# A change to a kernel

A Trainium2 kernel in raw Bass. Each change is traced through the code before it is run; then its result is given, and at the end why.

## The inputs

From the reference program:

~~~python
D_MODEL = 1024
BATCH = 1
SEQ = 256
DEPTH = 2
MIX_W = D_MODEL // 4
N_BRANCH = 4
CHUNK = 64
EPS = 1e-6
ROPE_BASE = 10000.0
CONV_K = 4
RET_HEADS = 4
RET_DK = MIX_W // RET_HEADS
RET_DV = MIX_W // RET_HEADS
SSD_HEADS = 4
SSD_P = MIX_W // SSD_HEADS
SSD_N = 128
SSD_GROUPS = 2
SSD_CONV_CH = MIX_W + 2 * SSD_GROUPS * SSD_N
GLA_HEADS = 4
GLA_DK = MIX_W // (2 * GLA_HEADS)
GLA_DV = MIX_W // GLA_HEADS
GLA_RANK = 16
GLA_TAU = 16.0
ML_HEADS = 4
ML_DK = MIX_W // ML_HEADS
ML_DV = MIX_W // ML_HEADS
D_FF = 2816
N_EXPERTS = 8
TOP_K = 2
EXPERT_FF = 2816
IN_SIZES = (
    MIX_W, MIX_W, MIX_W, MIX_W,
    MIX_W, SSD_CONV_CH, SSD_HEADS,
    GLA_HEADS * GLA_DK, GLA_HEADS * GLA_DK, MIX_W, MIX_W, GLA_RANK,
    2 * MIX_W, MIX_W, MIX_W, ML_HEADS, ML_HEADS,
    N_BRANCH * D_MODEL,
)
IN_COLS = sum(IN_SIZES)
Q_BLOCK = 128
NEG_INF = -1e30
MLA_HEADS = 8
QK_NOPE = 64
QK_ROPE = 32
V_HEAD = 64
Q_LORA = 256
KV_LORA = 128
ROPE_THETA = 10000.0
POOL_GROUPS = 4
def setup_inputs(seed=0):
    out = dict(first_inputs(seed))
    for name, value in second_inputs(seed + 1).items():
        if name != "x":
            out[name + "_2"] = value
    return out
def setup_inputs(seed=0):
    import zlib
    import numpy as np
    out = dict(_drawn_inputs(seed))
    spreads = {}
    factors = {'ret_norm_g': 4.864,
     'gla_norm_g': 2.789,
     'ml_conv_b': 3.07,
     'ml_b_i': 64.0,
     'ml_norm_g': 8.0,
     'g_cq_2': 5.71,
     'g_ckv_2': 3.471}
    for name, (base, spread) in spreads.items():
        noise = np.random.default_rng([zlib.crc32(name.encode()), seed]).standard_normal(out[name].shape)
        drawn = base * np.exp(spread * noise) if base else spread * noise
        out[name] = jnp.asarray(drawn.astype(out[name].dtype))
    for name, factor in factors.items():
        out[name] = (out[name] * factor).astype(out[name].dtype)
    return out
~~~

## The kernel

This version passes the check below. Parts that the changes do not touch are left out, as marked.

~~~python
import numpy as np
from contextlib import ExitStack
import concourse.bass as bass
from concourse import mybir
F32 = mybir.dt.float32
F32R = mybir.dt.float32r
I32 = mybir.dt.int32
U32 = mybir.dt.uint32
ALU = mybir.AluOpType
ACT = mybir.ActivationFunctionType
AX = mybir.AxisListType
P = 128
T = 2
S = T * P
D = 1024
# ... lines 16 to 18 left out
MW = 256
NBR = 4
# ... lines 21 to 94 left out
        at[k] = (off, off + v.shape[1])
        off += v.shape[1]
        cols.append(np.asarray(v, np.float32))
    return np.ascontiguousarray(np.concatenate(cols, 1)), at
def mask_rows():
    early = np.arange(S) % P < BLOCKED
    block = np.arange(S)[None, :] // P == np.arange(T)[:, None]
    q = np.broadcast_to((block & early)[:, None, :], (T, AH, S))
    k = np.broadcast_to(np.where(block & ~early, NEG, 0.0)[:, None, :], (T, AH, S))
    return np.ascontiguousarray(np.stack([q, k]).reshape(2, T, AH * S).astype(np.float32))
CHUNKS1 = [
    (SZ, 512, [("ch", ((SX, 128), (SX + 128, 128))), ("tok", 0, SZ, 256), ("tok", 1, SZ, 256)]),
    (SB, 512, [("ch", ((SB, 128), (SB + 128, 128))), ("ch", ((SC, 128), (SC + 128, 128)))]),
    (GR, 528, [("ch", ((MQ, 128), (MQ + 128, 128))), ("ch", ((GA, RANK),)), ("tok", 0, GR, 256), ("tok", 1, GR, 256)]),
    (MK, 512, [("ch", ((MK, 128), (MK + 128, 128))), ("tok", 0, MV, 256), ("tok", 1, MV, 256)]),
    (MO, 264, [("tok", 0, MO, 264), ("tok", 1, MO, 264)]),
    (SDT, 516, [("ch", ((GQ, 128), (GK, 128))), ("tok2", 0), ("tok2", 1)]),
    (RQ, 512, [("tok", 0, RQ, 512), ("tok", 1, RQ, 512)]),
    (RV, 512, [("tok", 0, RV, 512), ("tok", 1, RV, 512)]),
]
CHUNKS2 = [
    (CQ, 416, [("tok", 0, CQ, 416), ("tok", 1, CQ, 416)]),
    (PI, 512, [("tok", 0, PI, 512), ("tok", 1, PI, 512)]),
    (SV, 512, [("tok", 0, SV, 256), ("tok", 1, SV, 256), ("ch", ((CB, 128), (CB + 128, 128)))]),
    (CC, 512, [("ch", ((CC, 128), (CC + 128, 128))), ("ch", ((CX, 128), (CX + 128, 128)))]),
]
BR_ORDER2 = (3, 1, 2, 0)
BR_ORDER = (1, 3, 0, 2)
def bank_jobs1():
# ... lines 124 to 132 stand in the diff
def bank_jobs2():
    gate = lambda b, *ns: [("gate", b, n // 2, n % 2) for n in ns]
    merge = lambda b: [("merge", b, h, i) for h in range(2) for i in range(T)]
# ... lines 136 to 143 stand in the diff
def split_items1():
    items = [("proj", 6), ("proj", 7)]
    items += [("gate", b, h) for b in range(NBR) for h in range(2)]
    return items + [("wout", h) for h in range(2)]
def split_items2():
    items = [("proj", 1)]
    items += [("gate", b, h) for b in range(NBR) for h in range(2)]
    return items + [("wout", h) for h in range(2)]
class Pieces:
    def __init__(self):
        self.n, self.maker, self.of = 0, [], {}
    def add(self, key, count, maker):
        for q in range(count):
            self.of[key + (q,)] = self.n
            self.maker.append(maker)
            self.n += 1
    def nth(self, m):
        return self.maker[:m + 1].count(self.maker[m])
class Banks:
    def __init__(self, jobs, fill_base, act_base, dve_base, layer):
        self.jobs = jobs
        self.by = ["dve" if j[0] in ("merge", "wout") or (j[0] == "turn" and 4 <= j[1] < 8) else "act" for j in jobs]
        n_act, n_dve = self.by.count("act"), self.by.count("dve")
        self.fill0 = fill_base + layer * len(jobs)
        self.act0 = act_base + layer * n_act
        self.dve0 = dve_base + layer * n_dve
        self.end = (self.fill0 + len(jobs), self.act0 + n_act, self.dve0 + n_dve)
        self.index = {j: n for n, j in enumerate(jobs)}
    def filled(self, job):
# ... lines 173 to 177 left out
def build(nc, a, out):
# ... lines 179 to 184 left out
    with ctx:
# ... lines 186 to 199 left out
        gates = sb("gates", [P, 2, T, D])
# ... lines 201 to 241 left out
        ident, tri, ones, after = const("ident"), const("tri"), const("ones"), const("after")
# ... lines 243 to 247 left out
        g1 = gates[:, 1].rearrange("p t d -> p (t d)")
# ... lines 249 to 258 left out
        hs, hr = small[:, 4:12], small[:, 12:20]
# ... lines 260 to 264 left out
        g0 = gates[:, 0].rearrange("p t d -> p (t d)")
# ... lines 266 to 304 left out
        up_v = gates[:, 1, 0, 0:AH * VH]
# ... lines 306 to 308 left out
        y_sgu = u_gla[:, :, 0:MW]
# ... lines 310 to 367 left out
        for L in range(2):
            BK.append(Banks(bank_jobs1(), *base, 0))
            base = BK[-1].end
        for L in range(2):
# ... lines 372 to 374 left out
        MIX, FFN = [0] * 4, [0] * 3
        for L in range(4):
# ... lines 377 to 447 left out
        for L in range(2):
# ... lines 449 to 458 left out
            def branch_item(b):
                add_item((L, "branch", b), ring_slot(), [by_k(a["w_branch"][L, BR_ORDER[b]], 0, D)],
                         (filled, B.filled(("merge", b, 1, 1))))
            gate_items(0); gate_items(1); branch_item(0); gate_items(2); branch_item(1); gate_items(3)
            s = ring_slot()
            add_item((L, "branch", 2), s, [by_k(a["w_branch"][L, BR_ORDER[2]], 0, D), (second_half_view, a["w_branch"][L, BR_ORDER[3]].rearrange(
                "(k p) n -> p k n", p=P))], (filled, B.filled(("merge", 3, 1, 1))))
# ... lines 466 to 472 left out
        for l in range(2):
# ... lines 474 to 485 left out
            def branch2(b):
                w = a["w_br_" + "abcd"[BR_ORDER2[b]] + "_2"][l]
                add_item((L, "branch", b), ring_slot(), [by_k(w, 0, D)], (filled, B.filled(("merge", b, 1, 1))))
# ... lines 489 to 506 left out
        for l in range(2):
# ... lines 508 to 510 left out
            GAINS += [(gates[:, 1, k], ffn_gain_in[k], 16 * (l + 1), None) for k in range(2)]
# ... lines 512 to 644 left out
        def _(pe):
# ... lines 646 to 650 left out
            def open_bank(B, job):
                n = B.index[job]
                if n >= 4:
                    who, v = B.emptied(B.jobs[n - 4])
# ... lines 655 to 715 left out
                            ins = split_product(bank[:], hT_hi[:, k, it], hT_lo(k)[:, it], m, slice(kk * 512, (kk + 1) * 512),
                                                k == 0, k == KD - 1)
                        if q == 3:
                            ins.then_inc(filled, 1)
                        elif i == T - 1:
                            ins.then_inc(w_used, 1)
            def split_jobs(L, key, qs):
                B = BK[L]
                for q in qs:
                    m = PC.of[(L,) + key + (q,)]
                    if q == 0:
                        for i in range(T):
                            open_bank(B, key + (i,))
                    pe.wait_ge(*low_done(m))
                    for i in range(T):
                        it = slice(i * P, (i + 1) * P)
                        bank = pb[B.index[key + (i,)] % 4]
                        for kk in range(2):
                            k = 2 * q + kk
                            ins = split_product(bank[:], hT_hi[:, k, it], hT_lo(k)[:, it], m, slice(kk * 512, (kk + 1) * 512),
                                                k == 0, k == KD - 1)
                        if q == 3:
                            ins.then_inc(filled, 3 if L < 2 and key == ("wout", 1) and i == T - 1 else 1)
                    if q < 3:
                        ins.then_inc(w_used, 1)
            def chunk(L, c):
                lo, n, js = CHUNKS1[c]
                w = weights((L, "proj", c))
                for j, spec in enumerate(js):
# ... lines 745 to 761 stand in the diff
                            ins = mm(bank[:], yT[:, b % 2, kk, i * P:(i + 1) * P], w[:, kk, h * 512:(h + 1) * 512],
                                     start=kk == 0, stop=kk == 1)
                        ins.then_inc(filled, 1)
            def score_head(bank, kT, qT):
                mm(bank[:, 0:S], kT[:, 0:P], qT, start=True, stop=True)
                return mm(bank[:, S:S + P], kT[:, P:S], qT[:, P:S], start=True, stop=True)
            def weigh_values(banks, v, w=64):
                for i in range(T):
                    for h in range(NH):
                        parts = [(0, i * P)] + ([(1, S)] if i else [])
                        for n, (j, at) in enumerate(parts):
                            ins = mm(banks[i][:, h * w:(h + 1) * w], probs[:, h, at:at + P], v(j, h),
                                     start=n == 0, stop=n == len(parts) - 1)
                ins.then_inc(pv_mm, 1)
            def mixers(L):
                B = BK[L]
                acted(B, ("proj", 2, 1))
                if L:
                    pe.wait_ge(gla_put, 5 * L)
                for i in range(T):
                    ins = mm(mb[0][:, i * P:(i + 1) * P], ch_in[0:RANK, 12, i * P:(i + 1) * P], alpha_w[:, L, :],
                             start=True, stop=True)
                ins.then_inc(alpha_mm, 1)
                pe.wait_ge(hT_mix_split, 4 * L + 4)
                split_jobs(L, ("proj", 6), range(4))
                split_jobs(L, ("proj", 7), range(4))
                pe.wait_ge(soft_ready, L + 1)
                for i in range(T):
                    for j in range(i + 1):
# ... lines 791 to 824 left out
                pe.wait_ge(probs_ready, 3 * L + 1)
                weigh_values(mb[2:4], lambda j, h: xdt[:, j, h * 64:(h + 1) * 64])
                gate(L, 1, 0, 0)
                pe.wait_ge(o_read, 4 * L + 1)
                for h in range(NH):
                    m = mb[h]
                    mt = mrow_all[:, 1]
                    mm(m[:, 0:P], head_sel[:, h], mt[:, 0:P], start=True, stop=False)
                    mm(m[:, 0:P], ident, const("bigmask"), start=False, stop=True)
                    mm(m[:, P:S], head_sel[:, h], mt[:, P:S], start=True, stop=True)
                    mm(m[:, S:S + P], head_sel[:, h], mt[:, P:S], start=True, stop=False)
                    ins = mm(m[:, S:S + P], ident, const("bigmask"), start=False, stop=True)
                    if h == 0:
                        for i in range(T):
                            ins = mm(m[:, 384 + 4 * i:388 + 4 * i], mt[:, i * P:(i + 1) * P], ident[:, 0:NH], start=True, stop=True)
                    ins.then_inc(mbc_mm, 1)
                gate(L, 1, 0, 1)
                pe.wait_ge(ml_arg, 4 * (L + 1))
                pe.wait_ge(conv_ready, 2 * L + 2)
                for h in range(NH):
                    r = 64 * (h % 2)
                    ins = score_head(mb[h], conv[r:r + 64, 8 + h // 2, :], conv[r:r + 64, 6 + h // 2, :])
                ins.then_inc(scores_mm, 1)
                gate(L, 1, 1, 0)
                pe.wait_ge(probs_ready, 3 * L + 2)
                weigh_values(mb[0:2], lambda j, h: u_ml[:, j, h * (ML_V + 1):(h + 1) * (ML_V + 1)], ML_V + 1)
                pe.wait_ge(rot_ready, L + 1)
                for n in range(4):
                    for i in range(T):
# ... lines 854 to 859 stand in the diff
                pe.wait_ge(o_read, 4 * L + 2)
                for h in range(NH):
                    r = 64 * (h % 2)
                    ins = score_head(mb[h], ret_qk[r:r + 64, 2 + h // 2, :], ret_qk[r:r + 64, h // 2, :])
                ins.then_inc(scores_mm, 1)
                gate(L, 2, 0, 0)
                gate(L, 2, 0, 1)
# ... lines 867 to 872 stand in the diff
                for rnd in range(5):
                    if rnd in (0, 2):
                        pe.wait_ge(gla_kq, 2 * L + rnd // 2 + 1)
                    if rnd:
                        pe.wait_ge(gla_put, 5 * L + rnd)
                    for h in range(NH):
                        r = slice(32 * h, 32 * h + 32)
                        if rnd < 4:
                            for s_ in range(2):
                                lev = 2 * rnd + s_
                                for i in range(T):
                                    t_ = slice(i * P, (i + 1) * P)
                                    kk, qq = (gla_k[r, lev % 4, t_], gla_q[r, lev % 4, t_]) if lev < 7 else (
                                        ch_in[r, 11, t_], ch_in[r, 10, t_])
                                    ins = mm(mb[h][:, s_ * S + i * P:s_ * S + (i + 1) * P], kk, qq, start=True, stop=True,
                                             tile_position=(32 * h, 0))
                        else:
# ... lines 890 to 900 stand in the diff
                    g = u * NF + c
                    if c:
                        for i in range(T):
                            pe.wait_ge(h_ready, T * g - T + i + 1)
                        for kk in range(2):
                            for i in range(T):
                                ins = turn(mb[2][:, kk * S + i * P:kk * S + (i + 1) * P], fh[:, i, kk * P:(kk + 1) * P], ident)
                        ins.then_inc(ht_mm, 1)
                    if c == NF:
                        pe.wait_ge(ht_ready, g)
                        for i in range(T):
                            it = slice(i * P, (i + 1) * P)
                            for kk in range(2):
                                m = FFN[u] + pieces(NF) + kk
                                if i == 0:
                                    pe.wait_ge(*low_done(m))
                                for h in range(2):
                                    ins = split_product(pb[2 * i + h][:], fhT_hi[:, kk, it], fhT_lo[:, kk, it], m,
                                                        slice(h * 512, (h + 1) * 512), False, kk == 1)
                                if i == T - 1:
                                    ins.then_inc(w_used, 1)
                                elif kk == 1:
                                    ins.then_inc(tile_down, 1)
                        continue
                    for n, (pc, q) in enumerate(PIECE_LIST):
                        if pc != c:
                            continue
                        if u == 0 and c == 0 and q == 1:
# ... lines 929 to 1019 left out
            def gate2(L, b, *ns):
                for n in ns:
                    gate(L, b, n // 2, n % 2)
# ... lines 1023 to 1027 left out
            def merge2(L, b, src, n_k):
                w = weights((L, "branch", b))[:, 0:n_k * D].rearrange("p (k n) -> p k n", k=n_k)
                for h in range(2):
                    for i in range(T):
                        bank = open_bank(BK[L], ("merge", b, h, i))
# ... lines 1033 to 1036 left out
            def y_turn(L, b, n, src):
                job = ("yturn", b, n)
                bank = open_bank(BK[L], job)
                for kk in range(2):
                    for i in range(T):
                        ins = turn(bank[:, kk * S + i * P:kk * S + (i + 1) * P], src[:, i, (2 * n + kk) * P:(2 * n + kk + 1) * P], ident)
                ins.then_inc(filled, 1)
# ... lines 1044 to 1066 left out
            def mixers2(l):
# ... lines 1068 to 1103 left out
                gate2(L, 0, 0, 1)
# ... lines 1105 to 1116 left out
                gate2(L, 0, 2)
# ... lines 1118 to 1120 left out
                gate2(L, 0, 3)
                pe.wait_ge(qn_ready, l + 1)
                pe.wait_ge(kn_ready, l + 1)
                for i in range(T):
                    for k in range(2):
                        mm(mb[0][:, i * S:(i + 1) * S], cqT[:, k, i * P:(i + 1) * P], w_qr[:, k], start=k == 0, stop=k == 1)
                    ins = mm(mb[1 + i][:], ckvT[:, i * P:(i + 1) * P], w_v, start=True, stop=True)
                ins.then_inc(qrv_mm, 1)
                pe.wait_ge(vn_ready, l + 1)
                for i in range(T):
                    for g in range(4):
                        ins = mm(mb[3][:, i * MW + g * 64:i * MW + (g + 1) * 64], sgu_wT[:, g], sgu_v[:, i, g * 64:(g + 1) * 64],
                                 start=True, stop=True)
                ins.then_inc(sgu_mm, 1)
                gate2(L, 1, 0, 1)
                pe.wait_ge(q_rot_ready, l + 1)
                for kk in range(2):
                    for i in range(T):
                        ins = turn(mb[0][:, kk * S + i * P:kk * S + (i + 1) * P], q_rot[:, i, kk * P:(kk + 1) * P], ident)
                ins.then_inc(qrT_mm, 1)
                pe.wait_ge(convT_ready, l + 1)
                merge2(L, 0, convT, 2)
                gate2(L, 1, 2)
                pe.wait_ge(qrT_ready, l + 1)
                pe.wait_ge(y_sgu_ready, l + 1)
                pe.wait_ge(mask_in, 32 * (l + 1))
                scores2(l, 0)
                gate2(L, 1, 3)
                merge2(L, 1, poolT, 2)
                turn_probs(l, 0)
                gate2(L, 2, 0)
                att_values(l, 0)
# ... lines 1153 to 1169 stand in the diff
            for L in range(2):
                B = BK[L]
                turn_jobs(B, 0, xn, lambda i: (xn_ready, 4 * L + i + 1))
                for k in range(4):
                    acted(B, ("turn", k))
                chunk(L, 0)
                if L == 0:
                    pe.wait_ge(params_in, PARAMS_ALL)
                    pe.wait_ge(tables_in, 16)
                    turn(mb[0][:, 0:P], rows, ident).then_inc(rows_turned, 1)
                for c in range(1, 6):
                    chunk(L, c)
                if L == 0:
                    pe.wait_ge(perch_ready, 1)
                mixers(L)
                turn_jobs(B, 4, merged, lambda i: (merged_ready, L + 1))
                acted(B, ("turn", 7))
                split_jobs(L, ("wout", 0), range(4))
                split_jobs(L, ("wout", 1), range(2))
                turn_half(L, 0)
                split_jobs(L, ("wout", 1), range(2, 4))
                if L == 0:
                    ffn(0)
                else:
                    turn_half(L, 1)
                    for k in range(4):
                        acted(B, ("turn", 8 + k))
                    experts()
            for l in range(2):
# ... lines 1199 to 1218 left out
        def _(act):
            f = nc.scalar.activation
            def square_sums(n, ready):
                if n:
                    act.wait_ge(xn_ready, T * n)
                for i in range(T):
                    act.wait_ge(*ready(i))
                    f(gates[:, 0, i, :], x[:, i, :], ACT.Square, accum_out=ssq[:, i:i + 1]).then_inc(squares, 1)
            def bank_square(h, i, bank, ready):
                act.wait_ge(*ready)
                ins = f(gates[:, 0, i, h * 512:(h + 1) * 512], bank[:], ACT.Square, accum_out=ssq_half[:, 2 * h + i:2 * h + i + 1])
# ... lines 1230 to 1293 left out
            def high_to(m):
                high_parts(made[0], m)
                made[0] = m
# ... lines 1297 to 1306 left out
            def gate(L, b, h):
                B = BK[L]
                if b >= 2:
                    act.wait_ge(dve_emptied, B.emptied(("merge", b - 2, 1, 1))[1])
                for i in range(T):
                    job = ("gate", b, h, i)
                    empty(B, job, (gates[:, b % 2, i, h * 512:(h + 1) * 512], pb[B.index[job] % 4][:], ACT.Sigmoid, 1.0))
            def yturned(L, b):
                job = ("yturn", b)
                B = BK[L]
                empty(B, job, (yT[:, b % 2].rearrange("p k s -> p (k s)"), pb[B.index[job] % 4][:], ACT.Copy, 1.0))
            def mixers(L):
                M = MIX[L]
# ... lines 1320 to 1326 left out
                high_to(M + 2)
                proj(L, 5)
                high_to(M + 4)
                act.wait_ge(sp_abs, L + 1)
                f(sp_tmp[1], sp_tmp[0], ACT.Exp, scale=-1.0).then_inc(sp_exp, 1)
                high_to(M + 6)
                proj(L, 6)
                high_to(M + 8)
                high_to(M + 10)
                proj(L, 7)
                act.wait_ge(cums_mm, L + 1)
                f(gT[:], mb[0][:, 0:S], ACT.Copy, scale=-1.0 / 16.0).then_inc(g_ready, 1)
                high_to(M + 14)
                for h in range(NH):
                    act.wait_ge(seg_mm, 4 * L + h + 1)
                    if L and h == 0:
                        act.wait_ge(pv_mm, 4 * L)
                    f(probs[:, h, :], mb[h][:, 0:384], ACT.Exp).then_inc(seg_exp, 1)
                high_to(M + 16)
                gate(L, 0, 0)
                high_to(M + 18)
                gate(L, 0, 1)
                high_to(M + 20)
                act.wait_ge(pv_mm, 4 * L + 1)
                for h in range(NH):
                    act.wait_ge(ml_arg, 4 * L + h + 1)
                    f(probs[:, h, :], probs[:, h, :], ACT.Exp, scale=-1.0).then_inc(ml_exp, 1)
                act.wait_ge(negm_ready, L + 1)
                f(em, negm, ACT.Exp).then_inc(em_ready, 1)
                high_to(M + 22)
                gate(L, 1, 0)
                high_to(M + 24)
                act.wait_ge(qkt_mm, L + 1)
                for n in range(2):
# ... lines 1361 to 1384 stand in the diff
                for c in range(NF + 1):
                    g = u * NF + c
                    if c:
                        high_to(F + min(pieces(c) + 3, ALL_PIECES))
                        act.wait_ge(ht_mm, g)
                        f(fhT_hi[:].rearrange("p k s -> p (k s)"), mb[2][:], ACT.Copy).then_inc(ht_hi, 1)
                    if c < NF:
                        high_to(F + pieces(c + 1) + 1)
                        if c == 0:
                            act.wait_ge(rstd_ready, u + 1)
                        for i in range(T):
                            if i == 0:
                                act.wait_ge(gu_mm, g + 1)
                            else:
                                act.wait_ge(*place_used(F + pieces(c) + GU_PIECES - 1))
                            if g:
                                act.wait_ge(h_ready, T * (g - 1) + i + 1)
                            f(fsg[:, i, :], mb[i][:, 0:FC], ACT.Silu, scale=rstd[:, i:i + 1]).then_inc(silu_done, 1)
            def experts():
                act.wait_ge(ex_arg, 1)
                f(ex, ex, ACT.Exp).then_inc(ex_ready, 1)
                n_pass = passes(act)
                with act.Fori(0, n_pass) as t:
                    def high_parts(lo, hi):
                        for n in range(lo, hi):
                            c, q = PIECE_LIST[n]
                            if n == pieces(c):
                                act.wait_ge(e_arrived[c % NSLOT], e_landed(t, c))
                            act.wait_ge(e_used, t * ALL_PIECES + place_free(n) + NPIECE)
# ... lines 1414 to 1452 left out
            def mixers2(l):
                L = 2 + l
                B = BK[L]
                M = MIX[L]
# ... lines 1457 to 1464 left out
                high_to(M + 6)
                evac2(L, 3)
                f(kT[NOPE:NOPE + ROPE], mb[2][0:ROPE, S:2 * S].unsqueeze(1).to_broadcast([ROPE, AH, S]), ACT.Copy).then_inc(latT_ready, 1)
                high_to(M + 8)
# ... lines 1469 to 1473 left out
                high_to(M + 10)
# ... lines 1475 to 1478 left out
                    ins = f(qT[0:NOPE, h:h + 3:2], mb[n // 2][r:r + NOPE, :].rearrange("p (h s) -> p h s", h=2), ACT.Copy)
                ins.then_inc(qn_ready, 1)
                high_to(M + 12)
                act.wait_ge(kn_mm, l + 1)
                for n in range(4):
                    h, r = 4 * (n // 2) + n % 2, NOPE * (n % 2)
                    ins = f(kT[0:NOPE, h:h + 3:2], mb[2 + n // 2][r:r + NOPE, :].rearrange("p (h s) -> p h s", h=2), ACT.Copy)
                ins.then_inc(kn_ready, 1)
                high_to(M + 14)
                gate(L, 0, 1)
                act.wait_ge(qrv_mm, l + 1)
                f(q_rope[:].rearrange("p t n -> p (t n)"), mb[0][:], ACT.Copy)
                for i in range(T):
                    ins = f(v_tok[:, i], mb[1 + i][:], ACT.Copy)
                ins.then_inc(qrv_ready, 1)
                high_to(M + 18)
                gate(L, 1, 0)
                act.wait_ge(qrT_mm, l + 1)
                for hh in range(4):
                    ins = f(qT[NOPE:NOPE + ROPE, hh:AH:4], mb[0][32 * hh:32 * hh + 32, :].rearrange("p (g s) -> p g s", g=2), ACT.Copy)
                ins.then_inc(qrT_ready, 1)
                high_to(M + 20)
                att_exps(l, 0)
                high_to(M + 22)
                gate(L, 1, 1)
                high_to(M + 26)
                gate(L, 2, 0)
                high_to(M + 28)
# ... lines 1507 to 1523 stand in the diff
            for L in range(2):
                square_sums(2 * L, lambda i: (x_in[i], 16) if L == 0 else (x_ready, i + 1))
                turned(BK[L], 0)
                proj(L, 0)
                if L == 0:
                    act.wait_ge(params_in, PARAMS_ALL)
                    f(ea[:], bc[:, :, 4:8], ACT.Exp).then_inc(ea_ready, 1)
                proj(L, 1)
                proj(L, 2)
                mixers(L)
                merged_turned(L)
                high_to(MIX[L] + 48)
                added = lambda i: (dve_emptied, BK[L].emptied(("wout", 1, i))[1])
                if L == 0:
                    high_to(FFN[0] + 2)
                    turned_early(L, hT_hi)
                    high_to(FFN[0] + NPIECE)
                    turned(BK[L], 8, hT_hi, (2, 3))
                    square_sums(1, added)
                    ffn(0)
                else:
                    turned_early(L, hT)
                    square_sums(3, added)
                    turned(BK[L], 8, hT, (2, 3))
                    experts()
                    act.wait_ge(moe_mm, 1)
                    square_sums(4, lambda i: (x_ready, T + i + 1))
                    for i in range(T):
                        act.wait_ge(xn_ready, T * 4 + i + 1)
                        f(gates[:, 1, i, :], xn[:, i, :], ACT.Square, accum_out=ssq_gained[:, i:i + 1]).then_inc(squares, 1)
# ... lines 1554 to 1576 left out
        def _(v):
# ... lines 1578 to 1646 left out
                link(tt(s1, z, t2, ALU.mult))
                link(tt(s2, s1, s1, ALU.mult))
                link(ts(q, s2, 1.0 / 15.0, None, ALU.mult))
                for d in (13, 11, 9, 7, 5, 3):
                    link(stt(out=q, in0=q, scalar=1.0 / d, in1=s2, op0=ALU.add, op1=ALU.mult))
                link(stt(out=q, in0=q, scalar=1.0, in1=s1, op0=ALU.add, op1=ALU.mult))
                link(ts(X, X, 0.0, None, ALU.max))
                stt(out=X, in0=q, scalar=2.0, in1=X, op0=ALU.mult, op1=ALU.add).then_inc(soft_ready, 1)
                v.wait_ge(soft_ready, L + 1)
            def head_norm(L, b, branch, act_gate, whole):
                n = 1 if whole else NH
                w = MW // n
                sq = scratch[:].rearrange("p (t n) -> p t n", t=T)
                link(tt(sq, y[:], y[:], ALU.mult))
                ss, rr = hs[:, 0:T * n], hr[:, 0:T * n]
                link(nc.vector.tensor_reduce(ss, scratch[:].rearrange("p (g w) -> p g w", w=w), AX.X, ALU.add))
                link(ts(ss, ss, 1.0 / w, EPS, ALU.mult, ALU.add))
                rsqrt(rr, ss)
                yv = y[:].rearrange("p t (h w) -> p (t h) w", h=n)
                link(tt(yv, yv, rr.unsqueeze(2).to_broadcast([P, T * n, w]), ALU.mult))
                v.wait_ge(ygain_in, 64 * (L + 1))
                gb = ygain[:, branch * MW:(branch + 1) * MW].unsqueeze(1).to_broadcast([P, T, MW])
                if act_gate is not None:
                    link(tt(y[:], y[:], gb, ALU.mult))
                    tt(y[:], y[:], act_gate, ALU.mult).then_inc(y_ready, 1)
                else:
                    tt(y[:], y[:], gb, ALU.mult).then_inc(y_ready, 1)
                v.wait_ge(y_ready, 4 * L + b + 1)
            def take_y(L, b):
# ... lines 1676 to 1684 stand in the diff
                        g = gates[:, b % 2, i, h * 512:(h + 1) * 512]
                        m = merged[:, i, h * 512:(h + 1) * 512]
                        acted(B, ("gate", b, h, i))
                        v.wait_ge(filled, B.filled(job))
                        if b == 0:
                            tt(m, bank[:], g, ALU.mult).then_inc(dve_emptied, 1)
                        else:
                            tt(g, bank[:], g, ALU.mult).then_inc(dve_emptied, 1)
                        v.wait_ge(dve_emptied, B.emptied(job)[1])
                        if b:
                            ins = tt(m, m, g, ALU.add)
                            if (b, h, i) == (3, 1, 1):
                                ins.then_inc(merged_ready, 1)
                            else:
                                link(ins)
            def gla_levels(L, half):
                if half:
                    v.wait_ge(gla_mm, 5 * L + 2)
                for n in range(4):
                    b = 1 << (4 * half + n)
                    g = gT[:].rearrange("p (m s b) -> p m s b", s=2, b=b)
                    e = gla_e[:, n].rearrange("p (m s b) -> p m s b", s=2, b=b)
                    ref = g[:, :, 0, b - 1:b].to_broadcast([P, S // (2 * b), b])
                    tt(e[:, :, 0], ref, g[:, :, 0], ALU.subtract)
                    ins = tt(e[:, :, 1], g[:, :, 1], ref, ALU.subtract)
                ins.then_inc(gla_arg, 1)
                v.wait_ge(gla_exp, 2 * L + half + 1)
                tt(gla_k, gla_e, ch_in[:, 11:12].to_broadcast([P, 4, S]), ALU.mult)
                tt(gla_q, gla_e, ch_in[:, 10:11].to_broadcast([P, 4, S]), ALU.mult).then_inc(gla_kq, 1)
            def gla_put_levels(L, rnd):
                v.wait_ge(gla_mm, 5 * L + rnd + 1)
                for h in range(NH):
                    if rnd == 4:
# ... lines 1718 to 1720 left out
                    for s_ in range(2):
                        src = mb[h][:, s_ * S:(s_ + 1) * S].rearrange("p (a i) -> p a i", i=P)
                        msk = levmask[:, 2 * rnd + s_].bitcast(U32).unsqueeze(1).to_broadcast([P, T, P])
# ... lines 1724 to 1727 left out
                v.wait_ge(gla_put, 5 * L + rnd + 1)
            def mixers(L):
# ... lines 1730 to 1808 left out
                link(stt(out=den, in0=den, scalar=-1.0, in1=den, op0=ALU.mult, op1=ALU.max))
                link(tt(den, den, em, ALU.max))
                link(nc.vector.reciprocal(rden, den))
                for i in range(T):
                    ins = tt(y[:, i].rearrange("p (h w) -> p h w", h=NH), mb[i][:, 0:ML_O].rearrange("p (h w) -> p h w", h=NH)[:, :, 0:ML_V],
                             rden[:, 4 * i:4 * i + 4].unsqueeze(2).to_broadcast([P, NH, 64]), ALU.mult)
                ins.then_inc(o_read, 1)
                v.wait_ge(o_read, 4 * L + 2)
                head_norm(L, 1, 3, u_ml[:, :, ML_O:ML_O + MW], False)
                merge(L, 0)
                v.wait_ge(scores_mm, 3 * L + 3)
                v.wait_ge(pv_mm, 4 * L + 2)
                for h in range(NH):
                    tt(probs[:, h, 0:S], mb[h][:, 0:S], retdecay[:, h, 0:S], ALU.mult)
                    ins = tt(probs[:, h, S:384], mb[h][:, S:384], retdecay[:, h, 0:P], ALU.mult)
                ins.then_inc(probs_ready, 1)
                gla_levels(L, 0)
                take_y(L, 2)
                for i in range(T):
                    ins = cp(y[:, i], mb[i][:, 0:MW])
                ins.then_inc(o_read, 1)
                v.wait_ge(o_read, 4 * L + 3)
                head_norm(L, 2, 0, u_ret[:, :, 768:1024], False)
                merge(L, 1)
                v.wait_ge(pv_mm, 4 * L + 3)
                link(nc.vector.memset(probs[:].rearrange("p h n -> p (h n)"), 0.0))
                gla_put_levels(L, 0)
                gla_put_levels(L, 1)
                gla_levels(L, 1)
# ... lines 1838 to 1850 stand in the diff
                for i in range(T):
                    ins = stt(out=src[:, i, cols], in0=src[:, i, cols], scalar=r[:, i:i + 1], in1=ygain[:, gcol:gcol + w],
                              op0=ALU.mult, op1=ALU.mult)
                return ins
            def rope(dst, src, c_, s_, n):
                for i in range(T):
                    sv = src(i)
                    pc = c_[:, i, 0:n * ROPE].rearrange("p (g h c) -> p g h c", g=n, h=2)
                    ps_ = s_[:, i, 0:n * ROPE].rearrange("p (g h c) -> p g h c", g=n, h=2)
                    for h in range(2):
                        tt(pc[:, :, h], sv[:, :, h], cos2[:, i].unsqueeze(1).to_broadcast([P, n, ROPE // 2]), ALU.mult)
                        link(tt(ps_[:, :, h], sv[:, :, h], sin2[:, i].unsqueeze(1).to_broadcast([P, n, ROPE // 2]), ALU.mult))
                    d = dst(i)
                    tt(d[:, :, 0], pc[:, :, 0], ps_[:, :, 1], ALU.subtract)
                    ins = tt(d[:, :, 1], pc[:, :, 1], ps_[:, :, 0], ALU.add)
                return ins
            def row_factors(n, u):
                v.wait_ge(squares, T * (n + 1))
                link(ts(r_in, ssq, 1.0 / D, EPS, ALU.mult, ALU.add))
                rsqrt(rstd, r_in, (rstd_ready, u + 1))
            def post_mixers(n, L):
                B = BK[L]
                g, g_next = gains_landed(n), gains_landed(n + 1)
                cols = [slice(h * 512, (h + 1) * 512) for h in range(2)]
                bank = lambda h, i: pb[B.index[("wout", h, i)] % 4][:]
                for i in range(T):
                    v.wait_ge(half_squares, n - 6 + i + 1)
                    link(tt(merged[:, i, cols[0]], bank(0, i), g[:, cols[0]], ALU.mult))
                for i in range(T):
# ... lines 1880 to 1934 left out
            def merge2(L, b):
                B = BK[L]
                for h in range(2):
                    for i in range(T):
                        job = ("merge", b, h, i)
                        bank = pb[B.index[job] % 4]
                        g = gates[:, b % 2, i, h * 512:(h + 1) * 512]
# ... lines 1942 to 1974 left out
            def mixers2(l):
# ... lines 1976 to 2022 left out
                for i in range(T):
                    for g in range(4):
                        o = 100 + 12 * l + 8 + g
                        cs = slice(g * 64, (g + 1) * 64)
                        ins = stt(out=y_sgu[:, i, cs], in0=mb[3][:, i * MW + g * 64:i * MW + (g + 1) * 64], scalar=perch[:, o:o + 1],
# ... lines 2028 to 2274 left out
~~~

## The check

Each version is built for the chip and then run in the instruction-level simulator with its race detector on. The run must end, and the outputs must be finite and agree with the reference within bounds. A version can fail by a data race, a semaphore race, a deadlock, NaN or inf, wrong values, a read of memory that it has not written, or a refusal by the build. The simulator fills memory that was never written with NaN and refuses most reads of bytes that still belong to an earlier tile.

## Change 1, to the kernel above

~~~diff
--- before.py
+++ after.py
@@ -124,9 +124,14 @@
     jobs = [("turn", k) for k in range(4)]
     for c, (_, _, js) in enumerate(CHUNKS1):
         jobs += [("proj", c, j) for j in range(len(js))]
-    gates = lambda b: [("gate", b, h, i) for h in range(2) for i in range(T)]
-    merge = lambda b: [("yturn", b)] + [("merge", b, h, i) for h in range(2) for i in range(T)]
-    jobs += gates(0) + gates(1) + merge(0) + gates(2) + merge(1) + gates(3) + merge(2) + merge(3)
+    gate = lambda b, h: [("gate", b, h, i) for i in range(T)]
+    merge = lambda b, h: [("merge", b, h, i) for i in range(T)]
+    jobs += gate(0, 0) + gate(0, 1)
+    for b in range(1, NBR):
+        jobs += gate(b, 0) + [("yturn", b - 1)]
+        if b < NBR - 1:
+            jobs += gate(b, 1) + merge(b - 1, 0) + merge(b - 1, 1)
+    jobs += merge(2, 0) + gate(3, 1) + merge(2, 1) + [("yturn", 3)] + merge(3, 0) + merge(3, 1)
     jobs += [("turn", 4 + k) for k in range(4)] + [("wout", h, i) for h in range(2) for i in range(T)]
     jobs += [("turn", 8 + k) for k in range(4)]
     return jobs
@@ -136,8 +141,9 @@
     jobs = [("turn", k) for k in range(4)]
     for c, (_, _, js) in enumerate(CHUNKS2):
         jobs += [("proj", c, j) for j in range(len(js))]
-    jobs += gate(0, 0, 1, 2, 3) + gate(1, 0, 1) + merge(0) + gate(1, 2, 3) + merge(1) + gate(2, 0, 1, 2, 3)
-    jobs += [("yturn", 2, 0)] + merge(2) + gate(3, 0, 1, 2, 3) + [("yturn", 3, 0), ("yturn", 3, 1)] + merge(3)
+    jobs += gate(0, 0, 1, 2, 3) + gate(1, 0, 1) + merge(0) + gate(1, 2, 3) + merge(1)
+    jobs += gate(2, 0, 1) + [("yturn", 2, 0)] + gate(2, 2, 3) + merge(2)
+    jobs += gate(3, 0, 1) + [("yturn", 3, 0), ("yturn", 3, 1)] + gate(3, 2, 3) + merge(3)
     jobs += [("turn", 4 + k) for k in range(4)] + [("wout", h, i) for h in range(2) for i in range(T)]
     jobs += [("turn", 8 + k) for k in range(4)]
     return jobs
@@ -745,17 +751,18 @@
                     proj_job(BK[L], ("proj", c, j), w, lo, n, spec)
             def gate(L, b, h, half):
                 split_jobs(L, ("gate", b, h), (2 * half, 2 * half + 1))
-            def merge(L, b):
+            def y_turned(L, b):
                 bank = open_bank(BK[L], ("yturn", b))
                 pe.wait_ge(y_ready, 4 * L + b + 1)
                 for kk in range(2):
                     for i in range(T):
                         ins = turn(bank[:, kk * S + i * P:kk * S + (i + 1) * P], y[:, i, kk * P:(kk + 1) * P], ident)
                 ins.then_inc(filled, 1)
+            def merge(L, b, hs=range(2)):
                 at = 2 * D * (b == 3)
                 w = weights((L, "branch", b))[:, at:at + 2 * D].rearrange("p (k n) -> p k n", k=2)
                 acted(BK[L], ("yturn", b))
-                for h in range(2):
+                for h in hs:
                     for i in range(T):
                         bank = open_bank(BK[L], ("merge", b, h, i))
                         for kk in range(2):
@@ -854,6 +861,7 @@
                         ins = turn(mb[2 + n // 2][:, (n % 2) * S + i * P:(n % 2) * S + (i + 1) * P],
                                    u_ret[:, i, n * P:(n + 1) * P], ident)
                 ins.then_inc(qkt_mm, 1)
+                y_turned(L, 0)
                 gate(L, 1, 1, 1)
                 merge(L, 0)
                 pe.wait_ge(qkt_ready, L + 1)
@@ -867,6 +875,7 @@
                 pe.wait_ge(probs_ready, 3 * L + 3)
                 weigh_values(mb[0:2], lambda j, h: u_ret[:, j, 512 + h * 64:512 + (h + 1) * 64])
                 gate(L, 2, 1, 0)
+                y_turned(L, 1)
                 gate(L, 2, 1, 1)
                 merge(L, 1)
                 pe.wait_ge(o_read, 4 * L + 3)
@@ -890,11 +899,17 @@
                             ins = mm(mb[h][:, 0:P], gla_k[r, 3, 0:P], gla_q[r, 3, P:S], start=True, stop=True,
                                      tile_position=(32 * h, 0))
                     ins.then_inc(gla_mm, 1)
-                    if rnd < 4:
+                    if rnd < 3:
                         gate(L, 3, rnd // 2, rnd % 2)
-                merge(L, 2)
+                    if rnd == 2:
+                        y_turned(L, 2)
+                    if rnd == 3:
+                        merge(L, 2, (0,))
+                gate(L, 3, 1, 1)
                 pe.wait_ge(gla_put, 5 * L + 5)
                 weigh_values(mb[0:2], lambda j, h: u_gla[:, j, 4 + h * 64:4 + (h + 1) * 64])
+                merge(L, 2, (1,))
+                y_turned(L, 3)
                 merge(L, 3)
             def ffn(u):
                 for c in range(NF + 1):
@@ -1153,17 +1168,19 @@
                 gate2(L, 2, 1)
                 pe.wait_ge(y_att_ready, 2 * l + 1)
                 scores2(l, 1)
-                gate2(L, 2, 2, 3)
+                gate2(L, 2, 2)
+                y_turn(L, 2, 0, y_sgu)
+                gate2(L, 2, 3)
                 turn_probs(l, 1)
-                y_turn(L, 2, 0, y_sgu)
                 acted(B, ("yturn", 2, 0))
                 merge2(L, 2, sguT, 2)
                 gate2(L, 3, 0, 1)
                 att_values(l, 1)
-                gate2(L, 3, 2, 3)
+                gate2(L, 3, 2)
                 pe.wait_ge(y_att_ready, 2 * l + 2)
                 y_turn(L, 3, 0, y_att)
                 y_turn(L, 3, 1, y_att)
+                gate2(L, 3, 3)
                 acted(B, ("yturn", 3, 1))
                 merge2(L, 3, attT, 4)
             pe.wait_ge(ident_in, 16)
@@ -1361,24 +1378,25 @@
                     ins = f(ret_qk[:, 2 * n:2 * n + 2].rearrange("p b s -> p (b s)"), mb[2 + n][:], ACT.Copy)
                 ins.then_inc(qkt_ready, 1)
                 high_to(M + 26)
+                yturned(L, 0)
                 gate(L, 1, 1)
-                yturned(L, 0)
                 high_to(M + 28)
                 act.wait_ge(gla_arg, 2 * L + 1)
                 f(gla_e.rearrange("p l s -> p (l s)"), gla_e.rearrange("p l s -> p (l s)"), ACT.Exp).then_inc(gla_exp, 1)
                 high_to(M + 30)
                 gate(L, 2, 0)
                 high_to(M + 34)
+                yturned(L, 1)
                 gate(L, 2, 1)
-                yturned(L, 1)
                 high_to(M + 38)
                 act.wait_ge(gla_arg, 2 * L + 2)
                 f(gla_e.rearrange("p l s -> p (l s)"), gla_e.rearrange("p l s -> p (l s)"), ACT.Exp).then_inc(gla_exp, 1)
                 gate(L, 3, 0)
                 high_to(M + 40)
+                yturned(L, 2)
+                high_to(M + 42)
                 gate(L, 3, 1)
                 high_to(M + 44)
-                yturned(L, 2)
                 yturned(L, 3)
             def ffn(u):
                 F = FFN[u]
@@ -1507,17 +1525,17 @@
                 act.wait_ge(probsT_mm, 8 * l + 4)
                 att_exps(l, 1)
                 high_to(M + 30)
-                gate(L, 2, 1)
                 job = ("yturn", 2, 0)
                 empty(B, job, (sguT.rearrange("p k s -> p (k s)"), pb[B.index[job] % 4][:], ACT.Copy, 1.0))
+                gate(L, 2, 1)
                 high_to(M + 34)
                 gate(L, 3, 0)
                 high_to(M + 36)
-                gate(L, 3, 1)
-                high_to(M + 40)
                 for n in range(2):
                     job = ("yturn", 3, n)
                     empty(B, job, (attT[:, 2 * n:2 * n + 2].rearrange("p k s -> p (k s)"), pb[B.index[job] % 4][:], ACT.Copy, 1.0))
+                gate(L, 3, 1)
+                high_to(M + 40)
             act.dma_start(cst[:, 0:P], cdram[:, 0:P]).then_inc(ident_in, 16)
             act.dma_start(gain[:], a["mix_norm_g"][0].partition_broadcast(P)).then_inc(first_gain_in, 16)
             act.dma_start(cst[:, P:], cdram[:, P:]).then_inc(tables_in, 16)
@@ -1676,9 +1694,9 @@
                 v.wait_ge(pv_mm, 4 * L + b + 1)
                 if b:
                     v.wait_ge(filled, BK[L].filled(("yturn", b - 1)))
-            def merge(L, b):
+            def merge(L, b, hs=range(2)):
                 B = BK[L]
-                for h in range(2):
+                for h in hs:
                     for i in range(T):
                         job = ("merge", b, h, i)
                         bank = pb[B.index[job] % 4]
@@ -1838,13 +1856,14 @@
                 gla_put_levels(L, 2)
                 gla_put_levels(L, 3)
                 gla_put_levels(L, 4)
-                merge(L, 2)
+                merge(L, 2, (0,))
                 take_y(L, 3)
                 for i in range(T):
                     ins = cp(y[:, i], mb[i][:, 0:MW])
                 ins.then_inc(o_read, 1)
                 v.wait_ge(o_read, 4 * L + 4)
                 head_norm(L, 3, 2, u_gla[:, :, 4 + MW:], False)
+                merge(L, 2, (1,))
                 low_range(MIX[L] + 40, MIX[L] + 44)
                 merge(L, 3)
             def normed(src, n_g, cols, gcol, m, r, w):
~~~

### Trace

1. The hunks in order.
 - `bank_jobs1`: new order of gate, yturn and merge jobs. This fixes pb bank = index % 4 and the counts `filled`, `act_emptied` and `dve_emptied`.
 - `bank_jobs2`: yturn jobs of branches 2 and 3 move between the two gate halves.
 - PE `merge` split into `y_turned` and `merge(L, b, hs)`; touches `y`, `yT`, the pb banks, `filled`.
 - PE mixers: `y_turned(L, 0)` before `gate(L, 1, 1, 1)`.
 - PE mixers: `y_turned(L, 1)` before `gate(L, 2, 1, 1)`.
 - PE GLA loop: gate(3) halves only for rnd 0 to 2, `y_turned(L, 2)` at rnd 2, `merge(L, 2, (0,))` at rnd 3, `gate(L, 3, 1, 1)` after the loop, then the rest of merge 2, yturn 3, merge 3.
 - PE mixers2: `y_turn` calls moved between gate quarters.
 - ACT mixers and mixers2: `yturned` or its `empty` before the second gate half; one extra `high_to(M + 42)`.
 - DVE `merge` takes `hs`; merge 2 is split around `take_y(L, 3)`.

2. Job numbers for `bank_jobs1`, counted from the first gate job (only differences matter for "four before"): g00 = 0,1; g01 = 2,3; g10 = 4,5; yt0 = 6; g11 = 7,8; m0 = 9..12; g20 = 13,14; yt1 = 15; g21 = 16,17; m1 = 18..21; g30 = 22,23; yt2 = 24; m2 h=0 = 25,26; g31 = 27,28; m2 h=1 = 29,30; yt3 = 31; m3 = 32..35. The old list held 16 gates, 4 yturns and 16 merges, 36 jobs; the new one also has 36, so layer bases do not shift.

3. Is the fill order on the PE the list order? A gate job increments `filled` only at `if q == 3`, so in its second half. PE fills: g10; yt0; g11; m0; g20; yt1; g21; m1; g30 (rnd 1); yt2 (rnd 2); m2 h=0 (rnd 3); g31 (`gate(L, 3, 1, 1)` after the loop); m2 h=1; yt3; m3. That agrees with the list, so the counting of `filled` holds.

4. Is the emptying order right? ACT: g10, yt0, g11, g20, yt1, g21, g30, yt2, g31, yt3: list order. DVE: m0, m1, m2 h=0, m2 h=1, m3: list order. Counts agree on both sides.

5. Does the opening order matter? `split_jobs` opens at q == 0: `if q == 0: for i in range(T): open_bank(B, key + (i,))`, so both banks of a gate pair are opened in its first half, before any job the PE places between the halves. `open_bank` takes `who, v = B.emptied(B.jobs[n - 4])` for `n >= 4`. The rest of its body and of `emptied` is left out; the names and the bank choice `% 4` show that a bank is reused only after the job four earlier was emptied. Each case with a yturn between halves needs a check.

6. Branch 1: `gate(L, 1, 1, 0)` opens 7 and 8, needing 3 and 4 (g01, g10 first tile) emptied. Both were filled earlier on the PE and ACT empties them in its preceding gate calls. `y_turned(L, 0)` then opens 6, needing 2. Banks 2, 3, 0 relative: distinct. The crossing is harmless here.

7. Branch 2: `gate(L, 2, 1, 0)` opens 16 and 17, needing 12 (m0 last) and 13 (g20 first). Both were filled earlier. ACT reaches g20 once m0 is emptied by DVE `merge(L, 0)`. `y_turned(L, 1)` opens 15, needing 11. Distinct banks 0, 1, 3; open.

8. Branch 3, rounds run by hand at L = 0. rnd 0: `gate(L, 3, 0, 0)` opens 22, 23, needing 18, 19 (m1, already issued). rnd 1: `gate(L, 3, 0, 1)` fills 22, 23. rnd 2: `gate(L, 3, rnd // 2, rnd % 2)` = `gate(L, 3, 1, 0)`, so qs = (0, 1) and q = 0 opens ("gate",3,1,0) = 27 and ("gate",3,1,1) = 28. 27 needs 23 (g30 second tile), available. 28 needs 28 − 4 = 24, which is yt2.

9. Has yt2 been filled by then? Its matmuls come from `if rnd == 2: y_turned(L, 2)`, which stands after the gate call in the same round. So the PE waits for ACT to empty yt2. ACT's `yturned(L, 2)` goes through `empty`, and in the sequence the bank has no data until the PE's later `ins.then_inc(filled, 1)`. The PE stream is in order at its waits, so it never reaches that increment. Is the distance exact? yt2, m2 (h=0, i=0), m2 (h=0, i=1), g31 i=0, g31 i=1: four places. Base offsets cancel.

10. Could the ACT count reach the needed value without yt2? ACT order after g30 is `yturned(L, 2)`, then `gate(L, 3, 1)`; nothing else in ACT's job list lies between, and ACT itself blocks on the fill of yt2. So g30 leaves the count one short. Without such a wait yt2 and g31's second tile would share one pb bank, since 24 and 28 agree modulo 4, with the transposes landing in an accumulation still open. The wait is the reason to stop rather than to corrupt.

11. Do others break the ring? DVE after `gla_put_levels` for round 2 waits for `gla_mm` of rnd 3, which the PE has not issued. ACT waits for yt2. Every queue is held behind the PE, and no DMA fills yt2.

12. Could something earlier fail? `yT[:, b % 2]`: yt2 follows m0, and yt3 follows m1, in fill order, so ACT's wait on `filled` covers the readers. `y`: `take_y` waits `filled(("yturn", b - 1))` before overwriting it. `gates[:, b % 2]`: ACT waits for `dve_emptied` of the last merge of branch b − 2; g30 and g31 wait on m1, g20 on m0. DVE's add after m1's last multiply still reads `gates`; ACT's wait for `gla_arg` 2L + 2, which DVE raises after `merge(L, 1)`, covers it. No earlier race appears in the printed lines.

13. `bank_jobs2`: `gate2(L, 2, 2)` opens g21 pair with yt(2,0) before it in the list: sequence g20, g20, yt, g21, g21, so g21 needs the job before g20 pair's second and g20's first, both filled. Branch 3: g30, g30, yt, yt, g31, g31; g31 needs the g30 pair. No cycle, and the run does not get that far.

14. Weighing: the wait of job 28 on job 24 is certain on every schedule, met in layer 0 of the mixers. Nothing certain precedes it. Forecast: the PE stops in GLA round 2 and the run deadlocks.

Verdict before the run: it deadlocks (chance of passing: 3 in 100).

### Result

The version deadlocked.

~~~text
DeadlockException: Deadlock detected!
simulate(): machine quiescent with 14 timeline(s) still parked — deadlock:
  Core 0: PE waits for ACT, ACT waits for PE.
  The program has branches, so an instruction said to be still to come may never run.
  Core 0: PE is stuck at I-1935 (EventSemaphore, just before kernel.py:708): pb_act_emptied (Sem101) is 41 and must be >= 42. ACT I-9318 (Activation, kernel.py:1256) would add 1, but ACT is stuck at it; 128 more instructions would add to it.
  Core 0: ACT is stuck at I-9318 (Activation, kernel.py:1256): pb_filled (Sem
~~~

## Trying a fix

Step 9 holds. `pb_act_emptied` is 41 after four turns, 21 projection jobs and 16 later ones; yt2 supplies 42. PE needs that for job 28, while ACT waits on `pb_filled`; the message is cut there. `y_turned(L, 2)` must precede the opening `gate`.

~~~diff
--- before.py
+++ after.py
@@ -900,8 +900,8 @@
                                      tile_position=(32 * h, 0))
                     ins.then_inc(gla_mm, 1)
+                    if rnd == 2:
+                        y_turned(L, 2)
                     if rnd < 3:
                         gate(L, 3, rnd // 2, rnd % 2)
-                    if rnd == 2:
-                        y_turned(L, 2)
                     if rnd == 3:
                         merge(L, 2, (0,))
~~~

Job 24 is filled before job 28 asks for it, and the fill order is unchanged. Jobs 25 to 28 use four distinct banks. The new risk is that ACT runs `high_to(M + 40)` before emptying yt2, while the PE has used only g30's pieces; the old `high_to(M + 44)` ahead of `yturned(L, 2)` implies at least four piece places, which suffices. Left-out aliases and low parts, and the not yet reached `mixers2`, remain uncertain. Chance of passing: 84 in 100.

The patched version passed the check.

The run confirms the swap, and the passing check now also covers `mixers2`; the patched version was not run on a chip. The patch cures the fault and keeps every part of the change. It gives up only filling half of gate (3, 1) ahead of the transposes: its opening now waits for ACT to empty them. The risk at `high_to(M + 40)` did not come with the patch: in the first run ACT had already passed that call and stood at yt2, while the PE had used only g30's pieces, so the first message bears out the four piece places. No other printed place needs mending.

## Why change 1 failed

`open_bank` with `n >= 4` makes a job wait for the job four earlier in the list, so the Tensor engine has to fill that one before it opens this one. A split gate opens both banks at `q == 0`. The original list protected these lines by placing every branch 3 gate before yturn 2. A chip would hang too (not run): the waits form a cycle, and the Trainium skill's "Debugging Trainium Hangs" names unsatisfiable waits as a cause.

The trace in hindsight. The forecast before the first run was right; steps 8 to 10 decided it.

Step 13 is false where it says g21 needs "the job before g20 pair's second and g20's first". Its first tile needs the job before the pair's first tile, the last merge of branch 1, which the Tensor engine issues before `gate2(L, 2, 0)`; its second tile needs g20's first. No cycle follows, and the patched version keeps that order and passes.

Step 5 rested partly on the left-out bodies of `open_bank` and `emptied`; the message settles that the wait is on `pb_act_emptied`.

To carry over. When jobs in a four-bank ring are reordered, check for every opening that the job four places earlier in the list is filled earlier in the Tensor engine's own program, and that its emptying waits for nothing that this engine issues after the opening, taking into account that a split gate opens both its banks in its first half.
